# A change to a kernel

A Trainium2 kernel in raw Bass. Each change is traced through the code before it is run; then its result is given, and at the end why.

## The inputs

From the reference program:

~~~python
D_MODEL = 1024
BATCH = 1
SEQ = 256
DEPTH = 2
N_A_LAYERS = (DEPTH + 1) // 2
N_B_LAYERS = DEPTH // 2
N_DENSE = (DEPTH + 1) // 2
N_MOE = DEPTH // 2
MLA_HEADS = 8
QK_NOPE = 128
QK_ROPE = 64
V_HEAD = 128
Q_LORA = 384
KV_LORA = 256
ROPE_THETA = 10000.0
Q_BLOCK = 128
SWA_HEADS = 16
SWA_KV_HEADS = 2
SWA_HEAD_DIM = 64
WINDOW = 128
BLOCK = 128
REL_BUCKETS = 32
REL_MAX_DIST = 128
D_FF = 2816
N_EXPERTS = 8
TOP_K = 2
D_FF_EXPERT = 3584
EPS = 1e-6
NEG_INF = -1e30
kernel_name = "yoco_mla_swa_sink_t5_moe_trunk"
_drawn_inputs = setup_inputs
def setup_inputs(seed: int = 0) -> dict:
    key = jax.random.key(seed)
    ks = iter(jax.random.split(key, 40))
    f32 = jnp.float32
    def w(shape, fan_in):
        return jax.random.normal(next(ks), shape, f32) * (fan_in ** -0.5)
    def gain(shape):
        return 1.0 + 0.1 * jax.random.normal(next(ks), shape, f32)
    def small(shape, s=0.02):
        return s * jax.random.normal(next(ks), shape, f32)
    x = jax.random.normal(next(ks), (BATCH, SEQ, D_MODEL), f32)
    offset = jax.random.randint(next(ks), (BATCH, 1), 0, 1024, dtype=jnp.int32)
    positions = (offset + jnp.arange(SEQ, dtype=jnp.int32)[None, :]).astype(jnp.int32)
    kvw = SWA_KV_HEADS * SWA_HEAD_DIM
    return {
        "x": x,
        "positions": positions,
        "mla_w_in": w((N_A_LAYERS, D_MODEL, Q_LORA + KV_LORA + QK_ROPE), D_MODEL),
        "mla_g_q": gain((N_A_LAYERS, Q_LORA)),
        "mla_g_kv": gain((N_A_LAYERS, KV_LORA)),
        "mla_w_uq": w((N_A_LAYERS, Q_LORA, MLA_HEADS * (QK_NOPE + QK_ROPE)), Q_LORA),
        "mla_w_ukv": w((N_A_LAYERS, KV_LORA, MLA_HEADS * (QK_NOPE + V_HEAD)), KV_LORA),
        "mla_w_o": w((N_A_LAYERS, MLA_HEADS * V_HEAD, D_MODEL), MLA_HEADS * V_HEAD),
        "kv_g": gain((D_MODEL,)),
        "kv_w": w((D_MODEL, 2 * kvw), D_MODEL),
        "kv_b": small((2 * kvw,)),
        "swa_w_q": w((N_B_LAYERS, D_MODEL, SWA_HEADS * SWA_HEAD_DIM), D_MODEL),
        "swa_b_q": small((N_B_LAYERS, SWA_HEADS * SWA_HEAD_DIM)),
        "swa_sinks": small((N_B_LAYERS, SWA_HEADS), 0.5),
        "swa_w_o": w((N_B_LAYERS, SWA_HEADS * SWA_HEAD_DIM, D_MODEL), SWA_HEADS * SWA_HEAD_DIM),
        "swa_b_o": small((N_B_LAYERS, D_MODEL)),
        "rel_bias": small((REL_BUCKETS, SWA_HEADS), 0.5),
        "g_attn": gain((DEPTH, D_MODEL)),
        "g_ffn": gain((DEPTH, D_MODEL)),
        "ffn_w_gate": w((N_DENSE, D_MODEL, D_FF), D_MODEL),
        "ffn_w_up": w((N_DENSE, D_MODEL, D_FF), D_MODEL),
        "ffn_w_down": w((N_DENSE, D_FF, D_MODEL), D_FF),
        "moe_w_router": w((N_MOE, D_MODEL, N_EXPERTS), D_MODEL),
        "moe_w_gate": w((N_MOE, N_EXPERTS, D_MODEL, D_FF_EXPERT), D_MODEL),
        "moe_w_up": w((N_MOE, N_EXPERTS, D_MODEL, D_FF_EXPERT), D_MODEL),
        "moe_w_down": w((N_MOE, N_EXPERTS, D_FF_EXPERT, D_MODEL), D_FF_EXPERT),
        "g_final": gain((D_MODEL,)),
    }
def setup_inputs(seed=0):
    import zlib
    import numpy as np
    out = dict(_drawn_inputs(seed))
    spreads = {}
    factors = {'swa_b_q': 5.837, 'swa_sinks': 7.107}
    for name, (base, spread) in spreads.items():
        noise = np.random.default_rng([zlib.crc32(name.encode()), seed]).standard_normal(out[name].shape)
        drawn = base * np.exp(spread * noise) if base else spread * noise
        out[name] = __import__('jax').numpy.asarray(drawn.astype(out[name].dtype))
    for name, factor in factors.items():
        out[name] = (out[name] * factor).astype(out[name].dtype)
    return out
~~~

## The kernel

This version passes the check below. Parts that the changes do not touch are left out, as marked.

~~~python
from contextlib import ExitStack
import numpy as np
import concourse.bass as bass
from concourse import mybir
ALU = mybir.AluOpType
ACT = mybir.ActivationFunctionType
AX = mybir.AxisListType
F32 = mybir.dt.float32
F32R = mybir.dt.float32r
BF16 = mybir.dt.bfloat16
I32 = mybir.dt.int32
U32 = mybir.dt.uint32
P = 128
D = 1024
KD = D // P
S = 256
TT = S // P
EPS = 1e-6
# ... lines 19 to 31 left out
NE, DFE = 8, 3584
HALF_F = DFE // 2
CH = HALF_F // 4
TILES = HALF_F // P
Q = 32
SLOTS = 96
NARROW = 64
REST = SLOTS - NARROW
SWEEPS = -(-S // SLOTS)
ITEMS_MAX = NE * SWEEPS
# ... lines 42 to 48 left out
THIRDS = SLOTS // Q
LOOP_HEAD_AT = 144
C_ID, C_TRI, C_ONE, C_MLA, C_WIN, C_IOTA = 0, 128, 256, 384, 768, 1024
C_E8 = C_IOTA + SLOTS
# ... lines 53 to 57 left out
C_N = C_NEXT + SLOTS
# ... lines 59 to 66 left out
def constants():
# ... lines 68 to 77 left out
    c[:, C_IOTA:C_IOTA + SLOTS] = np.arange(SLOTS)
# ... lines 79 to 84 left out
    c[:, C_NEXT:C_NEXT + SLOTS] = np.arange(SLOTS) + 1
# ... lines 86 to 89 left out
class Semaphores:
    def __init__(self, sem):
# ... lines 92 to 114 left out
        self.rstd_ready = sem("rstd_ready")
        self.half_squares = sem("half_squares")
        self.eps_added = sem("eps_added")
        self.xn_ready = sem("xn_ready")
        self.xn_ready_a = sem("xn_ready_a")
        self.h_final = sem("h_final")
        self.gained_last = sem("gained_last")
        self.row_done = sem("row_done")
# ... lines 123 to 216 left out
        self.y_ready_a = sem("y_ready_a")
        self.y_ready_v = sem("y_ready_v")
# ... lines 219 to 227 left out
        self.sgt_ready = sem("sgt_ready")
        self.scat_mm = sem("scat_mm")
        self.h_added = sem("h_added")
def build(nc, x, positions, w_in, g_q, g_kv, w_uq, w_ukv, w_o, kv_g, kv_w, kv_b, swa_w_q, swa_b_q,
          swa_sinks, swa_w_o, swa_b_o, rel_bias, g_attn, g_ffn, f_gate, f_up, f_down, w_router,
          e_gate, e_up, e_down, g_final, consts, out):
    with ExitStack() as ctx:
# ... lines 235 to 241 left out
        ps = ctx.enter_context(nc.psum_tensor("ps", [P, 8, 512], F32))
# ... lines 243 to 245 left out
        h = sb("h", [P, TT, D])
        xn = sb("xn", [P, TT, D])
        xT = sb("xT", [P, KD, S])
# ... lines 249 to 255 left out
        stat = sb("stat", [P, 16])
# ... lines 257 to 269 left out
        ident = cst[:, C_ID:C_ID + P]
# ... lines 271 to 294 left out
        kT = xn[:].rearrange("p t n -> p (t n)").rearrange("p (k n) -> p k n", k=MH)
        v_rows = xT[:].rearrange("p k n -> p (k n)").rearrange("p (t n) -> p t n", t=TT)
# ... lines 297 to 305 left out
        xT_hi = over("xT_hi", [P, KD, S], "xT", 0)
# ... lines 307 to 314 left out
        bias1 = carve(AH * S, "p (k n) -> p k n", k=AH)
        onehot = sb("onehot", [P, 2, 3, P], BF16)
        assert used[0] <= 12288
        posq_i = sb("posq_i", [P, S], I32)
        posq = sb("posq", [P, S])
        posk_i = sb("posk_i", [P, 96], I32)
        posk = sb("posk", [P, 96])
        tabs_h = sb("tabs_h", [P, 2, 64])
        tabs = sb("tabs", [P, 64])
# ... lines 324 to 329 stand in the diff
        Q_BANK = (0, 5, 5, 5)
        SCORE_BANK, SOUT_BANK = (2, 3, 4, 7), 6
        def head_at(n):
            return 4 * (n // 4) + (0, 2, 1, 3)[n % 4]
        sqT = carve(G * S, "p (k n) -> p k n", k=G)
        skT = carve(S)
        sv = carve(TT * P, "p (t n) -> p t n", t=TT)
        spT = carve(4 * 3 * P, "p (k n) -> p k n", k=4)
        assert used[0] <= BIAS0
# ... lines 339 to 341 left out
        bo_row = xn[:, 0, :]
        used[0] = 0
        sel = carve(TT * SLOTS, "p (t n) -> p t n", t=TT)
        selg = carve(TT * SLOTS, "p (t n) -> p t n", t=TT)
        sgt = carve(TT * P, "p (t n) -> p t n", t=TT)
        xgT = carve(KD * SLOTS, "p (k n) -> p k n", k=KD)
        at_ysb = used[0]
        ysb = carve(D)
# ... lines 350 to 353 left out
        hhT = carve(2 * TILES * SLOTS, "p (a j n) -> p a j n", a=2, j=TILES)
# ... lines 355 to 357 left out
        gfin = xT2[:].rearrange("p k n -> p (k n)")[:, 0:D]
        assert at["xT2"] == at["xT"] + 4 * KD * S
        early_row = over("early_row", [P, PIECE], "xT", 0, F32)
# ... lines 361 to 390 left out
        units.append(("d", FCH - 1, 0, f_cols(FCH - 1) // P, D))
# ... lines 392 to 412 left out
        def ffn_piece(kind, c):
            name, n, last = "f%s%d" % (kind, c), f_cols(c), units_of(kind, c)[-1]
            if kind == "d":
                return (name, fd[:, 4 * c:4 * c + n // P, :], n // P, D, s.wlo_ready, last + 1)
            sem, count = (s.fgu_mm, 2) if name == "fg0" else (s.wlo_ready, last + 1)
# ... lines 418 to 423 left out
        stream += [
            ("kvw", kvw, KD, 256, s.sv_mm, 2),
            ("wq0", swq[:, 0:4, :], 4, D, s.sq_mm, 4),
            ("wq1", swq[:, 4:8, :], 4, D, s.sq_mm, 4),
# ... lines 428 to 452 left out
        pieces += [("d", half, part) for half in range(2) for part in range(TILES * D // PIECE)]
# ... lines 454 to 466 left out
        def piece_here(eng, i, m, first):
            if first and m in AHEAD_A:
                eng.wait_ge(s.ahead_loaded_a, 16 * len(AHEAD_A))
            elif first and m in AHEAD_B:
                eng.wait_ge(s.ahead_loaded_b, 16)
            elif first and m in AHEAD_C:
# ... lines 473 to 479 left out
        def down_row(r):
            c0 = (place(DOWN0, False) + D * r) % (LAPS * PIECE)
            return whole[:, c0:c0 + D]
        def down_pieces(r):
            return range(DOWN0 + D * r // PIECE, DOWN0 + (D * r + D - 1) // PIECE + 1)
        def last_down_row(m):
            return (PIECE * (m + 1 - DOWN0) - 1) // D
        def in_tail(r):
            return D * r + D > PIECE * (NP - DOWN0) - PIECE // 2
# ... lines 489 to 513 left out
        def _(sp):
            sp.dma_start(h[:, 0, :], x[0, 0:P, :]).then_inc(s.x_loaded0, 16)
            sp.dma_start(ident, consts[:, C_ID:C_ID + P]).then_inc(s.ident_loaded, 16)
            sp.dma_start(h[:, 1, :], x[0, P:2 * P, :]).then_inc(s.x_loaded1, 16)
            for n, (name, src, k, cols, _, _) in enumerate(stream):
                old = earlier_fill(n, slot_of[n])
                if old is not None:
                    sp.wait_ge(stream[old][4], stream[old][5])
                sp.dma_start(w_of(name), src).then_inc(slot_landed[slot_of[n]], 16)
                if name == "win_q":
                    sp.dma_start(cst[:, C_ID + P:C_N], consts[:, C_ID + P:C_N]).then_inc(s.consts_loaded, 16)
# ... lines 525 to 529 left out
            def room_for(i, m, first):
                if first and turn_of(m, True) < LAPS:
                    for sl in dense_under(m):
                        if sl >= 5:
                            sp.wait_ge(*used_up(NU - 1))
                        else:
                            sp.wait_ge(*stream[earlier_fill(DENSE, sl)][4:6])
                    return
                if not first and m < LAPS:
                    sp.wait_ge(s.down_mm, i * (2 * TILES) + (last_down_row(m + 2 * LAPS) + 2 - 2 * TILES))
# ... lines 540 to 545 left out
                if k < KD - 1:
                    sp.wait_ge(s.gu_read, i * (2 * KD - 2) + ((KD - 1) * (kind == "u") + k + 1))
                else:
                    sp.wait_ge(s.gate_mm if kind == "g" else s.up_mm, i * (2 * THIRDS) + 2 * THIRDS)
            def load_item(i, expert, first):
                for m in range(NP):
                    if first and m == 5:
                        sp.wait_ge(s.spT_mm, AH)
                        for ma, room in AHEAD_A.items():
                            sp.dma_start(room, piece_of_expert(ma, expert)).then_inc(s.ahead_loaded_a, 16)
                        sp.wait_ge(s.spv_mm, MH)
                        for ma, room in AHEAD_B.items():
                            sp.dma_start(room, piece_of_expert(ma, expert)).then_inc(s.ahead_loaded_b, 16)
                    if first and m == LAPS + 1:
                        sp.wait_ge(s.swo_mm, 4)
                        sp.wait_ge(s.router_mm, 2)
                        for ma, room in AHEAD_C.items():
                            sp.dma_start(room, piece_of_expert(ma, expert)).then_inc(s.ahead_loaded_c, 16)
# ... lines 564 to 566 left out
                    if m < NP - 1:
                        sp.dma_start(piece(m, first), piece_of_expert(m, expert)).then_inc(landing(m, first), 16)
                    else:
                        src, mid = piece_of_expert(m, expert), PIECE // 2
                        sp.dma_start(piece(m, first)[:, 0:mid], src[:, 0:mid]).then_inc(landing(m, first), 16)
                        sp.dma_start(piece(m, first)[:, mid:PIECE], src[:, mid:PIECE]).then_inc(s.tail_landed, 16)
            load_item(0, 0, True)
            sp.wait_ge(s.counts_ready, 1)
            sp.wait_ge(s.order_ready, 1)
            with sp.Fori(1, NE) as i:
                load_item(i, sp.value_load(order[0:1, bass.ds(i, 1)], min_val=0, max_val=NE - 1), False)
            items = sp.value_load(n_items[0:1, 0:1], min_val=NE, max_val=ITEMS_MAX)
            for sweep in range(1, SWEEPS):
                with sp.If(items > sweep * NE):
                    with sp.Fori(0, NE) as e:
                        load_item(e + sweep * NE, sp.value_load(order[0:1, bass.ds(e, 1)], min_val=0, max_val=NE - 1), False)
# ... lines 583 to 591 stand in the diff
        def _(pool):
            more = [
                (posq_i[:], positions[0:1, :].to_broadcast([P, S])),
                (kvb_row[:], kv_b[P:2 * P].rearrange("(a n) -> a n", a=1)),
                (wr[:, 0:KD, :], w_router[0].rearrange("(k p) e -> p k e", p=P)),
                (sinks_h[:], swa_sinks[0:1, :].to_broadcast([P, AH])),
            ]
            for kk in range(4):
                more.append((posk_i[32 * kk:32 * kk + 32, 0:64], positions[0:1, 64 * kk:64 * kk + 64].to_broadcast([32, 64])))
                more.append((posk_i[32 * kk:32 * kk + 32, 64:96], positions[0:1, 32 * kk:32 * kk + 32].to_broadcast([32, 32])))
            done = [0]
            def rstd(dst, src, n=1):
                done[0] += 1
                pool.wait_ge(s.ms_ready, done[0])
                nc.gpsimd.tensor_tensor(stat[:, dst:dst + n], stat[:, src:src + n], minus_half[:, 0:n], ALU.pow).then_inc(s.rstd_ready, 1)
            def rstd_rows():
                for t in range(TT):
                    rstd(4 + t, 2 + t)
            def rstd_of_halves(n, t):
                pool.wait_ge(s.half_squares, 4 * n + 2 * t + 1)
                nc.gpsimd.tensor_scalar(stat[:, 10 + t:11 + t], stat[:, 6 + t:7 + t], EPS, None, ALU.add).then_inc(s.eps_added, 1)
                rstd(4 + t, 2 + t)
            nc.gpsimd.memset(minus_half[:], -0.5).then_inc(s.pool_chain, 1)
            pool.wait_ge(s.pool_chain, 1)
            rstd_rows()
# ... lines 617 to 622 left out
            for kk in range(4):
                c = slice(AH * kk, AH * kk + AH)
# ... lines 625 to 631 left out
            for n in range(2):
                for t in range(TT):
                    rstd_of_halves(n, t)
            pool.wait_ge(s.sv_mm, 2)
            pool.dma_start(bo_row, swa_b_o[0:1, :].to_broadcast([P, D])).then_inc(s.rel_loaded, 16)
            pool.wait_ge(s.rel_loaded, 16 * 9)
            pool.wait_ge(s.xn_ready, 6)
            pool.wait_ge(s.xn_ready_a, 4)
            for t in range(TT):
                nc.gpsimd.tensor_tensor(h[:, t, :], h[:, t, :], bo_row, ALU.add).then_inc(s.bo_added, 1)
            pool.wait_ge(s.swo_mm, 2)
            for v in (slots[:, :, ITEMS_MAX:ITEMS_MAX + 1], ):
                nc.gpsimd.memset(v, -1.0).then_inc(s.cleared, 1)
            for v in (gates[:, :, ITEMS_MAX:ITEMS_MAX + 1], sgt[:]):
                nc.gpsimd.memset(v, 0.0).then_inc(s.cleared, 1)
# ... lines 647 to 654 stand in the diff
                act.activation(xn[:, t, :], h[:, t, :], ACT.Square, accum_out=stat[:, t:t + 1]).then_inc(s.ssq_ready, 1)
            loads = [
                (vecs[V_GA0:V_GA0 + 16, :], g_attn.rearrange("a (k n) -> (a k) n", n=P)),
                (vecs[V_GF0:V_GF0 + 16, :], g_ffn.rearrange("a (k n) -> (a k) n", n=P)),
                (vecs[V_KVG:V_KVG + 8, :], kv_g.rearrange("(k n) -> k n", n=P)),
                (vecs[V_GQ:V_GQ + 3, :], g_q[0].rearrange("(k n) -> k n", n=P)),
                (vecs[V_GKV:V_GKV + 2, :], g_kv[0].rearrange("(k n) -> k n", n=P)),
                (vecs[V_KVB:V_KVB + 1, :], kv_b[0:P].rearrange("(k n) -> k n", n=P)),
                (vecs[V_BQ:V_BQ + G, 0:HD], swa_b_q[0, 0:512].rearrange("(k n) -> k n", n=HD)),
# ... lines 664 to 668 left out
            def square_half(t, half, done, count, junk):
                act.wait_ge(done, count)
                act.activation(junk, h[:, t, half * 512:(half + 1) * 512], ACT.Square, scale=D ** -0.5,
                               accum_out=stat[:, 6 + 2 * half + t:7 + 2 * half + t]).then_inc(s.half_squares, 1)
            def mean_of_halves(n, t):
                act.wait_ge(s.half_squares, 4 * n + 2 * t + 2)
                act.wait_ge(s.eps_added, 2 * n + t + 1)
                act.activation(stat[:, 2 + t:3 + t], stat[:, 8 + t:9 + t], ACT.Identity, bias=stat[:, 10 + t:11 + t]).then_inc(s.ms_ready, 1)
            def scale_upper(n, t):
                act.wait_ge(s.rstd_ready, 5 + 2 * n + t)
                act.activation(xn[:, t, 512:D], h[:, t, 512:D], ACT.Copy, scale=stat[:, 4 + t:5 + t]).then_inc(s.xn_ready_a, 1)
# ... lines 680 to 688 left out
            for t in range(TT):
                act.wait_ge(s.latq_mm, t + 1)
                act.activation(cq[:, t, :], ps[:, 4 + t, 0:QL], ACT.Square, accum_out=stat[:, t:t + 1]).then_inc(s.ssq_ready, 1)
            for t in range(TT):
                act.wait_ge(s.latkv_mm, t + 1)
                act.activation(ckv[:, t, :], ps[:, 6 + t, 0:KVL], ACT.Square, accum_out=stat[:, 6 + t:7 + t]).then_inc(s.ssq_ready, 1)
# ... lines 695 to 700 left out
            for u in range(8):
                if u == 2:
                    act.wait_ge(s.cT_mm, 2)
                    for k in range(2):
                        act.activation(ckvT[:, k, :], ps[:, 0, k * S:(k + 1) * S], ACT.Copy, scale=gcol(V_GKV, k)).then_inc(s.ckvT_ready, 1)
# ... lines 706 to 717 left out
            for i in range(MH + 1):
                if i < MH:
                    act.wait_ge(s.negmax_ready, 2 * i + 2)
                    st = mstat[:, i, :]
                    act.activation(probs[:, i, 0:P], probs[:, i, 0:P], ACT.Exp, scale=MLA_SCALE, bias=st[:, 2:3],
                                   accum_out=st[:, 4:5]).then_inc(s.exp_ready, 1)
                    act.activation(probs[:, i, P:3 * P], probs[:, i, P:3 * P], ACT.Exp, scale=MLA_SCALE, bias=st[:, 3:4],
                                   accum_out=st[:, 5:6]).then_inc(s.exp_ready, 1)
# ... lines 726 to 730 left out
            def w_hi_part(q):
# ... lines 732 to 735 left out
                elif q >= 4:
# ... lines 737 to 740 left out
            for t in range(TT):
                for half in range(2):
                    square_half(t, half, s.h_attn0, 2 * t + half + 1, xn[:, t, half * 512:(half + 1) * 512])
                mean_of_halves(0, t)
# ... lines 745 to 764 left out
            for t in range(TT):
                for half in range(2):
                    square_half(t, half, s.fh_added, 4 * (FCH - 1) + 2 * t + half + 1, xn[:, t, half * 512:(half + 1) * 512])
                mean_of_halves(1, t)
# ... lines 769 to 779 left out
            def sexp(i):
# ... lines 781 to 783 left out
                act.activation(bias0[:, i, :], bias0[:, i, :], ACT.Exp, bias=sstat[:, 1, 0, i:i + 1],
                               accum_out=sstat[:, 4, 0, i:i + 1]).then_inc(s.sexp_ready, 1)
                act.activation(bias1[:, i, :], bias1[:, i, :], ACT.Exp, bias=sstat[:, 1, 1, i:i + 1],
                               accum_out=sstat[:, 4, 1, i:i + 1]).then_inc(s.sexp_ready, 1)
# ... lines 788 to 827 left out
            for t in range(TT):
                act.wait_ge(s.h_attn1, 2 * t + 2)
                act.activation(xn[:, t, :], h[:, t, :], ACT.Square, accum_out=stat[:, t:t + 1]).then_inc(s.ssq_ready, 1)
                act.wait_ge(s.ssq_ready, 7 + t)
                act.copy(xn[:, t, :], h[:, t, :]).then_inc(s.xn_ready, 1)
# ... lines 833 to 838 left out
            act.sem_inc(s.y_ready_a, 1)
            act.sem_inc(s.sgt_ready, 1)
            def upper_xgT(n):
                for j in range(4):
                    ins = act.activation(xgT[:, 4 + j, :], ps[:, GATHER_BANK + 1, j * SLOTS:(j + 1) * SLOTS], ACT.Copy, scale=gcol(V_GF1, 4 + j))
                ins.then_inc(s.xgT_ready_a, n)
            act.wait_ge(s.gath_first, 2)
            for j in range(4):
                ins = act.activation(xgT[:, j, :], ps[:, GATHER_BANK, j * SLOTS:(j + 1) * SLOTS], ACT.Copy, scale=gcol(V_GF1, j))
# ... lines 848 to 851 left out
            items = act.value_load(n_items[0:1, 0:1], min_val=NE, max_val=ITEMS_MAX)
            def act_item(i, narrow):
                n = 2 if narrow else THIRDS
                act.activation(stat[0:1, 12:13], cst[0:1, C_ONE:C_ONE + 1], ACT.Silu)
# ... lines 856 to 859 left out
                act.copy(sgt[0:SLOTS].rearrange("p t n -> p (t n)"), ps[0:SLOTS, 7, 0:S]).then_inc(s.sgt_ready, 1)
                act.wait_ge(s.gath_mm, i + 3)
                upper_xgT(1)
                act.wait_ge(s.down_mm, i * (2 * TILES) + (2 * TILES + 1))
                if narrow:
                    act.copy(ysb[0:NARROW, 0:512], ps[0:NARROW, DOWN_BANK, :]).then_inc(s.y_ready_a, 1)
                    return
                act.copy(ysb[NARROW:SLOTS, 512:1024], ps[SLOTS:P, DOWN_BANK, :]).then_inc(s.act_chain, 1)
                act.copy(ysb[0:SLOTS, 0:512], ps[0:SLOTS, DOWN_BANK, :]).then_inc(s.y_ready_a, 1)
            with act.Fori(0, items) as i:
                many = act.value_load(wide[0:1, bass.ds(i, 1)], min_val=0, max_val=1)
                with act.If(many > 0):
# ... lines 872 to 881 stand in the diff
            act.activation(xn[:, 1, 512:D], xn[:, 1, 512:D], ACT.Copy, scale=stat[:, 5:6]).then_inc(s.row_done_a, 1)
            act.wait_ge(s.row_done_a, 1)
            act.dma_start(orow[1][:, 512:D], xn[:, 1, 512:D]).then_inc(s.out_stored, 16)
        @block.tensor
        def _(pe):
            def rows_to_T(n, t, off):
                pe.wait_ge(s.xn_ready, 2 * n + t + 1)
                for k in range(KD):
                    if k == 4 and n >= 1:
                        pe.wait_ge(s.xn_ready_a, 2 * (n - 1) + t + 1)
                    mm = pe.transpose(ps[:, off + 2 * t + k // 4, (k % 4) * P:(k % 4 + 1) * P], xn[:, t, k * P:(k + 1) * P], ident)
# ... lines 893 to 896 left out
            pe.transpose(ps[:, 4, 0:V_N], vecs[:], ident[0:V_N, 0:V_N]).then_inc(s.vecT_mm, 1)
            rows_to_T(0, 1, 0)
            pe.wait_ge(s.vecT_ready, 1)
            def cq_T():
                pe.wait_ge(s.cq_ready, 2)
                for k in range(3):
                    for t in range(TT):
                        mm = pe.transpose(ps[:, k // 2, (k % 2) * S + t * P:(k % 2) * S + (t + 1) * P],
                                          cq[:, t, k * P:(k + 1) * P], ident)
                mm.then_inc(s.cT_mm, 1)
            for name, bank, n, sem in (("win_q", 4, QL, s.latq_mm), ("win_kv", 6, KVL + ROPE, s.latkv_mm)):
                weights_here(pe, name)
                w = w_of(name)
                for t in range(TT):
                    if (name, t) == ("win_kv", 1):
                        cq_T()
                    for k in range(KD):
                        if k % 4 == 0:
                            pe.wait_ge(s.xT_ready, 2 * t + 1 + k // 4)
                        mm = pe.matmul(ps[:, bank + t, 0:n], xT[:, k, t * P:(t + 1) * P], w[:, k, :],
# ... lines 917 to 919 left out
            for half in range(2):
                if half == 1:
                    pe.wait_ge(s.ckv_ready, 2)
                    for k in range(2):
                        for t in range(TT):
                            mm = pe.transpose(ps[:, 0, k * S + t * P:k * S + (t + 1) * P], ckv[:, t, k * P:(k + 1) * P], ident)
                    mm.then_inc(s.cT_mm, 1)
                    pe.wait_ge(s.krope_ready, 2)
                    for t in range(TT):
                        mm = pe.transpose(ps[:, 1, t * P:(t + 1) * P], kr[:, t, :], ident)
# ... lines 930 to 959 left out
            for k in range(4):
                for t in range(TT):
                    mm = pe.transpose(ps[:, 4 + k // 2, (k % 2) * S + t * P:(k % 2) * S + (t + 1) * P],
                                      qr[:, t, k * P:(k + 1) * P], ident)
# ... lines 964 to 986 left out
            def probs_T(i):
# ... lines 988 to 990 left out
                for b in range(3):
                    mm = pe.transpose(ps[:, 4 + i % 2, b * P:(b + 1) * P], probs[:, i, b * P:(b + 1) * P], ident)
# ... lines 993 to 1004 left out
            def wo_product(t, half, heads):
                out, c = ps[:, 2 * t + half, :], slice(t * P, (t + 1) * P)
# ... lines 1007 to 1036 left out
            def ffn_passes(out, lhs, rhs_hi, rhs_lo, nk, first, last, t):
                c = slice(t * P, (t + 1) * P)
# ... lines 1039 to 1042 left out
                for k in range(nk):
                    mm = pe.matmul(out, lhs[0][:, k, c], rhs_lo[:, k, :], start=False, stop=(last and k == nk - 1))
# ... lines 1045 to 1082 left out
            def ffn_T(c, t):
# ... lines 1084 to 1088 left out
                for j in range(f_cols(c) // P):
                    mm = pe.transpose(bank[:, j, :], fhh[:, t, j * P:(j + 1) * P], ident)
# ... lines 1091 to 1143 left out
            def sq_products(u):
# ... lines 1145 to 1148 left out
                for j in range(2):
                    g = 2 * u + j
                    for k in range(KD):
                        for v in range(KVH):
                            c0 = (v * G + g) * HD
                            mm = pe.matmul(ps[v * HD:(v + 1) * HD, Q_BANK[u], j * S:(j + 1) * S], wq[k // 4][:, k % 4, c0:c0 + HD],
                                           xT[:, k, :], start=(k == 0), stop=(k == KD - 1))
# ... lines 1156 to 1168 left out
            def sprobs_T(n):
# ... lines 1170 to 1173 left out
                pe.transpose(ps[:, n % 2, 0:P], bias0[:, i, :], ident)
                pe.transpose(ps[:, n % 2, P:2 * P], bias1[:, i, 0:P], ident)
                pe.transpose(ps[:, n % 2, 2 * P:3 * P], bias1[:, i, P:2 * P], ident).then_inc(s.spT_mm, 1)
            def spv(p):
# ... lines 1178 to 1183 left out
                for w, c0, p0, first, last in ((v0, 0, 0, True, True), (v0, P, P, True, False), (v1, P, 2 * P, False, True)):
                    for j in range(2):
                        mm = pe.matmul(o[64 * j:64 * j + 64, c0:c0 + P], w, spT[:, (2 * p + j) % 4, p0:p0 + P], start=first, stop=last)
# ... lines 1187 to 1190 left out
            def swo_product(n, tiles, first, last):
                t, half = n // 2, n % 2
                w = w_of("swo%d" % half)
                for k in tiles:
                    mm = pe.matmul(ps[:, SWO_BANK[n], :], soT[:, k, t * P:(t + 1) * P], w[:, k, :],
                                   start=(first and k == tiles[0]), stop=(last and k == tiles[-1]))
                if last:
# ... lines 1198 to 1246 left out
            def keep_busy(bank, n):
                pe.matmul(ps[:, bank, 0:n], ident, cst[:, 0:n], start=True, stop=True)
            def h_to_T(t, half):
                pe.wait_ge(s.h_attn1, 2 * t + half + 1)
                for j in range(4):
                    k = 4 * half + j
                    mm = pe.transpose(ps[:, HT_BANK[2 * t + half], j * P:(j + 1) * P], h[:, t, k * P:(k + 1) * P], ident)
                mm.then_inc(s.hT_mm, 1)
            def router(t, half):
                pe.wait_ge(s.hT_ready, 2 * t + half + 1)
                for k in range(4 * half, 4 * half + 4):
                    mm = pe.matmul(ps[:, 2, t * KD * NE:(t + 1) * KD * NE], xT[:, k, t * P:(t + 1) * P],
# ... lines 1259 to 1283 left out
            def gather(between=None):
                for k in range(KD):
                    if between and k == 5:
                        between()
                    for t in range(TT):
                        mm = pe.matmul(ps[:, GATHER_BANK + k // 4, (k % 4) * SLOTS:(k % 4 + 1) * SLOTS], xn[:, t, k * P:(k + 1) * P], sel[:, t, :],
# ... lines 1290 to 1293 left out
            def wide_step(bank, slots, left, right, first, last):
                thirds = [slots[:, 32 * j:32 * j + 32] for j in range(3)]
                for j in range(3):
                    pe.matmul(ps[32 * j:32 * j + 32, bank, :], thirds[j], left, start=first, stop=last)
                pe.matmul(ps[SLOTS:P, bank, :], thirds[2], right, start=first, stop=last)
                for j, cols in ((0, 0), (1, 0), (0, LASTQ), (1, LASTQ)):
                    q = 32 * j + cols // 4
                    mm = pe.matmul(ps[q:q + 32, bank + 1, 0:LASTQ], thirds[j], right[:, cols:cols + LASTQ], start=first, stop=last)
                return mm
            def products(i, kind, k, narrow, first_item):
# ... lines 1304 to 1311 left out
                first, last = k == 0, k == KD - 1
                for a in range(2):
                    for j in range(n):
                        if kind == "u" and first:
                            pe.wait_ge(s.sg_ready, i * (2 * THIRDS) + done_at(a, j, n))
                        lhs = xgT[:, k, Q * j:Q * j + Q]
                        for q in range(4):
                            c0 = (4 * a + q) * CH
                            mm = pe.matmul(ps[Q * q:Q * q + Q, bank_of(a, j), 0:CH], lhs, w[:, c0:c0 + CH], start=first, stop=last)
                        if last:
# ... lines 1322 to 1337 stand in the diff
                              start=True, stop=True).then_inc(s.scat_mm, 1)
            def scatter_T(i):
                pe.wait_ge(s.selg_ready, i * 2 + 3)
                pe.wait_ge(s.h_added, i * 4 + 5)
                pe.transpose(ps[0:SLOTS, 7, 0:P], selg[:, 0, :], ident)
                pe.transpose(ps[0:SLOTS, 7, P:2 * P], selg[:, 1, :], ident).then_inc(s.sgt_mm, 1)
            def down(i, half, j, narrow, first_item):
                r = half * TILES + j
                for m in down_pieces(r):
# ... lines 1347 to 1350 left out
                if r == 0:
                    pe.wait_ge(s.sgt_ready, i + 2)
# ... lines 1353 to 1355 left out
                first, last = r == 0, r == 2 * TILES - 1
                if narrow:
                    lhs = hhT[:, half, j, 0:NARROW]
                    pe.matmul(ps[0:NARROW, DOWN_BANK, :], lhs, w[:, 0:512], start=first, stop=last)
                    mm = pe.matmul(ps[64:64 + NARROW, DOWN_BANK + 1, :], lhs, w[:, 512:1024], start=first, stop=last)
                else:
                    mm = wide_step(DOWN_BANK, hhT[:, half, j, :], w[:, 0:512], w[:, 512:1024], first, last)
                mm.then_inc(s.down_mm, 1)
            for q in (s.down_mm, s.gath_mm, s.gath_first, s.sgt_mm, s.scat_mm):
# ... lines 1365 to 1372 left out
            items = found[0]
            def pe_item(i, narrow, first):
                for k in range(KD):
                    products(i, "g", k, narrow, first)
                    if k == 2:
                        scatter(i, 0, nothing=first)
                    if k == 4:
                        scatter(i, 1, nothing=first)
# ... lines 1381 to 1391 left out
            many = pe.value_load(wide[0:1, 0:1], min_val=0, max_val=1)
            with pe.If(many < 1):
                pe_item(0, True, True)
            with pe.Else():
                pe_item(0, False, True)
            with nc.Fori(1, items, engines=[mybir.EngineType.PE], hint_back_edge=True,
                         head_slot={mybir.EngineType.PE: LOOP_HEAD_AT}) as i:
                many = pe.value_load(wide[0:1, bass.ds(i, 1)], min_val=0, max_val=1)
                with pe.If(many < 1):
# ... lines 1401 to 1408 stand in the diff
            def link(ins):
                chain[0] += 1
                ins.then_inc(s.dve_chain, 1)
                dve.wait_ge(s.dve_chain, chain[0])
            squares, norms = [0], [0]
            def mean_squares(dst, src, width, n=1, tiles=1):
                squares[0] += tiles
                norms[0] += 1
                dve.wait_ge(s.ssq_ready, squares[0])
                dve.tensor_scalar(stat[:, dst:dst + n], stat[:, src:src + n], 1.0 / width, EPS, ALU.mult, ALU.add).then_inc(s.ms_ready, 1)
            def norm_rows(t, gain=None):
                mean_squares(2 + t, t, D)
                dve.wait_ge(s.rstd_ready, norms[0])
                if gain is None:
                    dve.tensor_scalar(xn[:, t, :], h[:, t, :], stat[:, 4 + t:5 + t], None, ALU.mult).then_inc(s.xn_ready, 1)
                else:
                    dve.scalar_tensor_tensor(out=xn[:, t, :], in0=h[:, t, :], scalar=stat[:, 4 + t:5 + t], in1=gain,
                                             op0=ALU.mult, op1=ALU.mult).then_inc(s.xn_ready, 1)
            def scale_lower(t):
                norms[0] += 1
                dve.wait_ge(s.rstd_ready, norms[0])
                dve.tensor_scalar(xn[:, t, 0:512], h[:, t, 0:512], stat[:, 4 + t:5 + t], None, ALU.mult).then_inc(s.xn_ready, 1)
# ... lines 1431 to 1440 left out
            def reduced(dst, quarter):
                link(dve.tensor_scalar(ang[:, 1], ang[:, 0], float(1 / TWO_PI), quarter, ALU.mult, ALU.add))
                link(dve.tensor_scalar(ang[:, 1], ang[:, 1], MAGIC, MAGIC, ALU.add, ALU.subtract))
                link(dve.scalar_tensor_tensor(out=ang[:, 2], in0=ang[:, 1], scalar=-C1, in1=ang[:, 0], op0=ALU.mult, op1=ALU.add))
                link(dve.scalar_tensor_tensor(out=ang[:, 2], in0=ang[:, 1], scalar=-C2, in1=ang[:, 2], op0=ALU.mult, op1=ALU.add))
                link(dve.scalar_tensor_tensor(out=ang[:, 2], in0=ang[:, 1], scalar=-C3, in1=ang[:, 2], op0=ALU.mult, op1=ALU.add))
                link(dve.tensor_scalar(ang[:, 2], ang[:, 2], quarter * TWO_PI, PI_LO, ALU.add, ALU.min))
# ... lines 1448 to 1451 left out
            evac_xT(0, 0, 0, xT, V_GA0)
            evac_xT(0, 1, 0, xT, V_GA0)
# ... lines 1454 to 1462 left out
            dve.wait_ge(s.rstd_ready, 3)
            for t in range(TT):
                dve.tensor_scalar(cq[:, t, :], ps[:, 4 + t, 0:QL], stat[:, 12 + t:13 + t], None, ALU.mult).then_inc(s.cq_ready, 1)
# ... lines 1466 to 1469 left out
            dve.wait_ge(s.rstd_ready, 4)
            for t in range(TT):
                dve.tensor_scalar(ckv[:, t, :], ps[:, 6 + t, 0:KVL], stat[:, 14 + t:15 + t], None, ALU.mult).then_inc(s.ckv_ready, 1)
            dve.wait_ge(s.sincos_ready, 2)
            for t in range(TT):
# ... lines 1475 to 1483 left out
                link(dve.tensor_tensor(krv[:, 0, HALF:ROPE], c, d, ALU.add))
# ... lines 1485 to 1491 left out
            for t in range(TT):
# ... lines 1493 to 1506 left out
                dve.tensor_tensor(o[:, :, HALF:ROPE], a, b, ALU.add).then_inc(s.qrope_ready, 1)
# ... lines 1508 to 1511 left out
            def mla_max(i):
                dve.wait_ge(s.score_mm, i + 1)
                st = mstat[:, i, :]
                dve.tensor_tensor(probs[:, i, :], ps[:, i % 4, 0:3 * P], cst[:, C_MLA:C_MLA + 3 * P], ALU.add).then_inc(s.s_ready, 1)
# ... lines 1516 to 1540 left out
            link(dve.tensor_scalar(posk[:], posk[:], cst[:, C_THR:C_THR + 1], None, ALU.add))
# ... lines 1542 to 1551 left out
            def add_out(n, mm, done, bank=(0, 1, 2, 3)):
                t, half = n // 2, n % 2
                dve.wait_ge(mm, n + 1)
                hv = h[:, t, half * 512:(half + 1) * 512]
                dve.tensor_tensor(hv, hv, ps[:, bank[n], :], ALU.add).then_inc(done, 1)
            def w_lo_part(q):
# ... lines 1558 to 1562 left out
                elif q >= 4:
                    dve.wait_ge(*used_up(q - 2))
                dve.tensor_tensor(lo, w, hi.bitcast(F32), ALU.subtract).then_inc(s.wlo_ready, 1)
            def evac_xT_split(t):
# ... lines 1567 to 1571 left out
                for b in range(2):
                    part = (slice(None), slice(4 * b, 4 * b + 4), slice(t * P, (t + 1) * P))
# ... lines 1574 to 1592 left out
            def bias_out(r):
                dve.wait_ge(s.bias_mm, r + 1)
                for dst, c0, nj, m, n in ((bias1, 0, 2, C_WIN, S), (bias0, 128, 1, C_WIN + P, P)):
# ... lines 1596 to 1598 left out
                    dve.tensor_tensor(o, src, mask.unsqueeze(3).to_broadcast([P, nj, 4, AH]), ALU.add).then_inc(s.bias_ready, 1)
# ... lines 1600 to 1613 left out
            def ffn_add(n):
                c, t, half, _ = downs[n]
                dve.wait_ge(s.fdown_mm, n + 1)
                hv = h[:, t, half * 512:(half + 1) * 512]
# ... lines 1618 to 1620 left out
                dve.tensor_tensor(hv, hv, ps[:, 5 + n % 2, :], ALU.add).then_inc(s.fh_added, 1)
# ... lines 1622 to 1648 left out
            evac_xT(2, 0, 0, xT, V_GA1)
            evac_xT(2, 1, 0, xT, V_GA1)
            def swa_scores(q):
                for i in range(4 * q, 4 * q + 4):
                    dve.wait_ge(s.sscore_mm, i + 1)
                    b = SCORE_BANK[i % 4]
                    dve.scalar_tensor_tensor(out=bias0[:, i, :], in0=ps[:, b, 0:P], scalar=SWA_SCALE, in1=bias0[:, i, :],
                                             op0=ALU.mult, op1=ALU.add).then_inc(s.ss_ready, 1)
                    dve.scalar_tensor_tensor(out=bias1[:, i, :], in0=ps[:, b, P:3 * P], scalar=SWA_SCALE, in1=bias1[:, i, :],
                                             op0=ALU.mult, op1=ALU.add).then_inc(s.ss_ready, 1)
                c = slice(4 * q, 4 * q + 4)
# ... lines 1660 to 1666 left out
            def swa_norm(q):
                c = slice(4 * q, 4 * q + 4)
                dve.wait_ge(s.sexp_ready, 8 * q + 8)
                dve.wait_ge(s.esink_ready, q + 1)
                link(dve.tensor_tensor(sstat[:, 6, :, c], sstat[:, 4, :, c], sstat[:, 3, :, c], ALU.add))
# ... lines 1672 to 1685 left out
            def evac_hT(t, half):
                dve.wait_ge(s.hT_mm, 2 * t + half + 1)
                src = ps[:, HT_BANK[2 * t + half], :].rearrange("p (k n) -> p k n", k=4)
                dve.tensor_copy(xT[:, 4 * half:4 * half + 4, t * P:(t + 1) * P], src).then_inc(s.hT_ready, 1)
# ... lines 1690 to 1694 left out
            mean_squares(2, 0, D)
# ... lines 1696 to 1698 left out
            mean_squares(3, 1, D)
            dve.wait_ge(s.cleared, 3)
            for q in (s.sel_ready, s.selg_ready, s.y_ready_v, s.xgT_ready_v, s.h_added):
# ... lines 1702 to 1714 left out
            dve.tensor_tensor(mask, o1, o2, ALU.add).then_inc(s.route_mask, 1)
            link(dve.tensor_tensor(z[:, :, 0:1], top[:, :, 1:2], top[:, :, 0:1], ALU.subtract))
            dve.wait_ge(s.rstd_ready, norms[0])
            dve.tensor_tensor(z[:, :, 0:1], z[:, :, 0:1], stat[:, 4:6].unsqueeze(2), ALU.mult).then_inc(s.gate_arg, 1)
            dve.wait_ge(s.route_cum_mm, 1)
            cum = rt[:, :, 64:72]
            link(dve.scalar_tensor_tensor(out=cum, in0=ps[:, 1, 0:TT * NE].rearrange("p (t n) -> p t n", t=TT), scalar=1.0, in1=mask,
                                          op0=ALU.add, op1=ALU.mult))
            for t in range(TT):
                dve.tensor_scalar(sel[:, t, :], cst[:, C_NEXT:C_NEXT + SLOTS], cum[:, t, 0:1], stat[:, 4 + t:5 + t], ALU.is_equal, ALU.mult).then_inc(s.sel_ready, 1)
# ... lines 1725 to 1729 left out
            def in_order(dst, v, n):
# ... lines 1731 to 1733 left out
                return dve.tensor_reduce(dst, part, AX.X, ALU.add)
            dve.tensor_reduce(top_count, counts, AX.X, ALU.max)
            link(dve.scalar_tensor_tensor(out=key, in0=counts, scalar=NARROW + 0.5, in1=cst[:, C_KEY:C_KEY + NE], op0=ALU.is_ge, op1=ALU.add))
            for w in range(1, SWEEPS):
                dve.tensor_scalar(more[:, w - 1:w], top_count, w * SLOTS + 0.5, float(NE), ALU.is_ge, ALU.mult)
            link(dve.tensor_tensor(below, key.unsqueeze(2).to_broadcast([P, NE, NE]), key.unsqueeze(1).to_broadcast([P, NE, NE]), ALU.is_gt))
            dve.tensor_reduce(rt[:, 0, 28:29], more, AX.X, ALU.add)
            link(dve.tensor_reduce(rank, below, AX.X, ALU.add))
            dve.tensor_scalar(n_items[:, 0:1], rt[:, 0, 28:29], float(NE), None, ALU.add)
# ... lines 1743 to 1745 left out
            for w in range(SWEEPS):
                wide_w = dve.tensor_scalar(wide[:, w * NE:(w + 1) * NE], placed, w * SLOTS + NARROW + 0.5, None, ALU.is_ge)
# ... lines 1748 to 1753 left out
            for w in range(SWEEPS):
                link(dve.tensor_scalar(slots[:, :, w * NE:(w + 1) * NE], moved[:, 1:3, :], -1.0 - w * SLOTS, None, ALU.add))
            dve.wait_ge(s.gate_exp, 1)
            link(dve.tensor_scalar(z[:, :, 2:3], z[:, :, 1:2], 1.0, None, ALU.add))
# ... lines 1758 to 1761 left out
            link(dve.tensor_tensor(g1, g1, o2, ALU.add))
# ... lines 1763 to 1765 left out
            iota = cst[:, C_IOTA:C_IOTA + SLOTS]
            items = dve.value_load(n_items[0:1, 0:1], min_val=NE, max_val=ITEMS_MAX)
            def add_rows(i, j, done=s.h_added):
                t, half = j // 2, j % 2
                dve.wait_ge(s.scat_mm, i * 4 + (j + 2))
                hv = h[:, t, half * 512:(half + 1) * 512]
                dve.tensor_tensor(hv, hv, ps[:, SCATTER_BANK[j], :], ALU.add).then_inc(done, 1)
            def dve_item(i, narrow):
                n = 2 if narrow else THIRDS
                for j in range(4):
                    add_rows(i, j)
# ... lines 1777 to 1780 left out
                for t in range(TT):
                    dve.tensor_scalar(sel[:, t, :], iota, slots[:, t, bass.ds(i + 1, 1)], stat[:, 4 + t:5 + t], ALU.is_equal, ALU.mult).then_inc(s.sel_ready, 1)
# ... lines 1783 to 1798 left out
                dve.tensor_tensor(xgT[:, 0:4, :], ps[:, GATHER_BANK, 0:4 * SLOTS].rearrange("p (k n) -> p k n", k=4),
                                  vecT[:, V_GF1:V_GF1 + 4].unsqueeze(2).to_broadcast([P, 4, SLOTS]), ALU.mult).then_inc(s.xgT_ready_v, 1)
                dve.wait_ge(s.down_mm, i * (2 * TILES) + (2 * TILES + 1))
                if narrow:
                    dve.tensor_copy(ysb[0:NARROW, 512:1024], ps[64:64 + NARROW, DOWN_BANK + 1, :]).then_inc(s.y_ready_v, 1)
                else:
                    dve.tensor_copy(ysb[0:NARROW, 512:768], ps[0:NARROW, DOWN_BANK + 1, 0:LASTQ]).then_inc(s.y_last, 1)
                    dve.tensor_copy(ysb[0:NARROW, 768:1024], ps[64:64 + NARROW, DOWN_BANK + 1, 0:LASTQ]).then_inc(s.y_ready_v, 1)
            with dve.Fori(0, items) as i:
                many = dve.value_load(wide[0:1, bass.ds(i, 1)], min_val=0, max_val=1)
                with dve.If(many > 0):
# ... lines 1810 to 1825 stand in the diff
def kernel(**inputs):
    import concourse.bacc as bacc
    from concourse.bass_utils import run_bass_kernel_spmd
    nc = bacc.Bacc("TRN2", target_bir_lowering=False, num_devices=1)
    arrays, args = {}, []
    for name in _INS:
        a = np.ascontiguousarray(inputs[name])
        arrays["in_" + name] = a
        args.append(nc.dram_tensor("in_" + name, a.shape, mybir.dt.from_np(a.dtype), kind="ExternalInput").ap())
    arrays["consts"] = constants()
    args.append(nc.dram_tensor("consts", (P, C_N), F32, kind="ExternalInput").ap())
    args.append(nc.dram_tensor("out_0", (1, S, D), F32, kind="ExternalOutput").ap())
# ... lines 1838 to 1840 left out
~~~

## The check

Each version is built for the chip and then run in the instruction-level simulator with its race detector on. The run must end, and the outputs must be finite and agree with the reference within bounds. A version can fail by a data race, a semaphore race, a deadlock, NaN or inf, wrong values, a read of memory that it has not written, or a refusal by the build. The simulator fills memory that was never written with NaN and refuses most reads of bytes that still belong to an earlier tile.

## Change 1, to the kernel above

~~~diff
--- before.py
+++ after.py
@@ -324,6 +324,7 @@
         tab_parts = sb("tab_parts", [P, 3, 64], BF16)
         used[0] = 0
         SCATTER_BANK = (6, 7, 6, 7)
+        LAST_BANK = (0, 1, 2, 3)
         SWO_BANK = (5, 3, 4, 7)
         HT_BANK = (0, 1, 6, 0)
         GATHER_BANK, DOWN_BANK = 4, 6
@@ -583,9 +584,9 @@
                 with sp.Else():
                     sp.nop()
             rows = out[0].rearrange("(t p) d -> t p d", p=P)
-            sp.wait_ge(s.row_done, 1)
+            sp.wait_ge(s.row_done, 2)
             sp.dma_start(rows[0], xn[:, 0, :]).then_inc(s.out_stored, 16)
-            sp.wait_ge(s.row_done, 2)
+            sp.wait_ge(s.row_done, 3)
             sp.dma_start(rows[1][:, 0:512], xn[:, 1, 0:512]).then_inc(s.out_stored, 16)
             sp.wait_ge(s.out_stored, 48)
         @block.gpsimd
@@ -647,8 +648,7 @@
             rstd_rows()
             pool.wait_ge(s.gu_read, KD - 1 + 6)
             pool.dma_start(gfin, g_final.rearrange("(a n) -> a n", a=1).to_broadcast([P, D])).then_inc(s.rel_loaded, 16)
-            rstd_of_halves(2, 0)
-            rstd_of_halves(2, 1)
+            rstd_rows()
         @block.scalar
         def _(act):
             def squares(t):
@@ -872,10 +872,14 @@
                     act_item(i, False)
                 with act.Else():
                     act_item(i, True)
-            for t in range(TT):
-                for half in range(2):
-                    square_half(t, half, s.h_final, 2 * t + half + 1, xT[:].rearrange("p k n -> p (k n)")[:, half * 512:(half + 1) * 512])
-                mean_of_halves(2, t)
+            junk = xT[:].rearrange("p (j k) n -> p j (k n)", j=4)
+            for j in range(3):
+                square_half(j // 2, j % 2, s.h_final, j + 1, junk[:, j, :])
+                if j == 1:
+                    mean_of_halves(2, 0)
+            act.wait_ge(s.gained_last, 1)
+            act.activation(junk[:, 3, :], ps[:, LAST_BANK[3], :], ACT.Square, scale=D ** -0.5, accum_out=stat[:, 9:10]).then_inc(s.half_squares, 1)
+            mean_of_halves(2, 1)
             orow = out[0].rearrange("(t p) d -> t p d", p=P)
             act.wait_ge(s.gained_last, 1)
             act.wait_ge(s.rstd_ready, 12)
@@ -1322,16 +1326,14 @@
                             mm.then_inc(s.gate_mm if kind == "g" else s.up_mm, step_of(a, j, n))
                 if not last:
                     mm.then_inc(s.gu_read, 1)
-            def scatter(i, t, last=False, nothing=False):
+            def scatter(i, t, nothing=False):
                 if t == 0:
                     pe.wait_ge(s.y_ready_a, i + 1)
                     pe.wait_ge(s.y_ready_v, i + 1)
                     pe.wait_ge(s.sgt_ready, i + 1)
                 for half in range(2):
                     j = 2 * t + half
-                    if t == 1 and last:
-                        pe.wait_ge(s.h_final, half + 1)
-                    elif t == 1:
+                    if t == 1:
                         pe.wait_ge(s.h_added, i * 4 + (half + 2))
                     pe.matmul(ps[:, SCATTER_BANK[j], :], sgt[0:SLOTS, t, :],
                               cst[0:SLOTS, 0:512] if nothing else ysb[0:SLOTS, half * 512:(half + 1) * 512],
@@ -1401,8 +1403,15 @@
                     pe_item(i, True, False)
                 with pe.Else():
                     pe_item(i, False, False)
-            scatter(items, 0, True)
-            scatter(items, 1, True)
+            pe.wait_ge(s.h_added, items * 4 + 1)
+            pe.matmul(ps[:, LAST_BANK[3], :], ident, h[:, 1, 512:D], start=True, stop=False)
+            pe.wait_ge(s.y_ready_a, items + 1)
+            pe.wait_ge(s.y_ready_v, items + 1)
+            pe.wait_ge(s.sgt_ready, items + 1)
+            for j in range(4):
+                t, half = j // 2, j % 2
+                pe.matmul(ps[:, LAST_BANK[j], :], sgt[0:SLOTS, t, :], ysb[0:SLOTS, half * 512:(half + 1) * 512],
+                          start=(j < 3), stop=True).then_inc(s.scat_mm, 1)
         @block.vector
         def _(dve):
             chain = [0]
@@ -1810,16 +1819,28 @@
                     dve_item(i, False)
                 with dve.Else():
                     dve_item(i, True)
-            for j in range(4):
-                add_rows(items, j, s.h_final)
             dve.wait_ge(s.rel_loaded, 16 * 10)
-            dve.wait_ge(s.h_final, 4)
-            dve.tensor_tensor(xn[:, 1, 512:D], h[:, 1, 512:D], gfin[:, 512:D], ALU.mult).then_inc(s.gained_last, 1)
-            for t, c in ((0, slice(0, D)), (1, slice(0, 512))):
-                norms[0] += 1
-                dve.wait_ge(s.rstd_ready, norms[0])
+            def with_eps(t):
+                dve.wait_ge(s.half_squares, 8 + 2 * t + 1)
+                dve.tensor_scalar(stat[:, 10 + t:11 + t], stat[:, 6 + t:7 + t], EPS, None, ALU.add).then_inc(s.eps_added, 1)
+            def out_rows(t, c):
                 dve.scalar_tensor_tensor(out=xn[:, t, c], in0=h[:, t, c], scalar=stat[:, 4 + t:5 + t], in1=gfin[:, c],
                                          op0=ALU.mult, op1=ALU.mult).then_inc(s.row_done, 1)
+            for j in range(3):
+                t, half = j // 2, j % 2
+                dve.wait_ge(s.scat_mm, items * 4 + (j + 2))
+                hv = h[:, t, half * 512:(half + 1) * 512]
+                dve.tensor_tensor(hv, hv, ps[:, LAST_BANK[j], :], ALU.add).then_inc(s.h_final, 1)
+            with_eps(0)
+            dve.wait_ge(s.scat_mm, items * 4 + 5)
+            dve.tensor_tensor(xn[:, 1, 512:D], ps[:, LAST_BANK[3], :], gfin[:, 512:D], ALU.mult).then_inc(s.gained_last, 1)
+            dve.wait_ge(s.h_final, 3)
+            dve.wait_ge(s.rstd_ready, 11)
+            out_rows(0, slice(0, 512))
+            with_eps(1)
+            out_rows(0, slice(512, D))
+            dve.wait_ge(s.rstd_ready, 12)
+            out_rows(1, slice(0, 512))
 _INS = ["x", "positions", "mla_w_in", "mla_g_q", "mla_g_kv", "mla_w_uq", "mla_w_ukv", "mla_w_o", "kv_g", "kv_w", "kv_b",
         "swa_w_q", "swa_b_q", "swa_sinks", "swa_w_o", "swa_b_o", "rel_bias", "g_attn", "g_ffn", "ffn_w_gate", "ffn_w_up",
         "ffn_w_down", "moe_w_router", "moe_w_gate", "moe_w_up", "moe_w_down", "g_final"]
~~~

### Trace

1. The hunks, in order.
 - `LAST_BANK = (0, 1, 2, 3)` names four PSUM banks.
 - SP: the `row_done` thresholds go from 1, 2 to 2, 3.
 - Pool: two `rstd_of_halves(2, t)` calls become `rstd_rows()`, so Pool no longer writes stat 10 and 11 or increments `eps_added` there.
 - ACT: junk widens to four 512-column parts of `xT`; three squares read `h`, and the fourth reads PSUM bank 3 after `gained_last`.
 - PE: `scatter` loses `last`.
 - PE tail: an identity product of `h[:, 1, 512:D]` opens bank 3, then four scatter products go to banks 0 to 3.
 - DVE tail: three adds to `h`, two `with_eps`, the gain product from bank 3, and three `out_rows`.

2. PE counts. `scat_mm` is in the list `for q in (s.down_mm, s.gath_mm, s.gath_first, s.sgt_mm, s.scat_mm)`, whose body is left out. The loop's wait `i * 4 + (j + 2)` fits a starting value of 1 and four increments per item. With items = 8 the loop leaves 33; the tail gives 34, 35, 36, 37. DVE waits `items * 4 + (j + 2)` = 34, 35, 36 for j = 0 to 2, then `items * 4 + 5` = 37. These match.

3. Does PE read `h[:, 1, 512:D]` too early? `h_added` is also in a list of primed semaphores, and `scatter_T` waits `i * 4 + 5`, which for i = 7 is 33. The new `pe.wait_ge(s.h_added, items * 4 + 1)` is also 33, so all four adds of the last trip are done. Those adds cover the item before the last. The last item's product is what the tail matmuls add. No later instruction writes that quarter of `h`, because the DVE loop is now `range(3)`. Nothing is missing or counted twice.

4. Is the accumulation in bank 3 sound? The opener has `start=True, stop=False`, then j = 0, 1, 2 go to other banks with `start=True`, then j = 3 has `start=False, stop=True`. The Trainium skill's PSUM page says `first_mm` clears only the bank of its own output, on the quadrants written. Banks 0 to 2 therefore leave bank 3's bits set. Both writers cover 128 partitions and 512 columns, so j = 3 adds everywhere. `out = ident.T @ h` is `h`, with K = 128 and N = 512. `h` and `ident` already meet as operands in `h_to_T`, and `sgt` already meets fp32 `cst` in `scatter(nothing=...)`.

5. Could banks 0 to 3 still be in use by the last item? `bank_of` is left out. Any gate or up result must be evacuated on its way into `hhT` before the last `down` step reads it, and PE issues the tail after that step. PE writes land in program order. Banks 4 and 5 hold the gather, and 6 and 7 the down product. The opener runs before the `y_ready` waits, but it touches neither 6 nor 7. The data flow closes this question, though the wait lines between are not all printed.

6. Removed waits: `scatter(items, 1, True)` waited on `h_final` because banks 6 and 7 were reused. The four tail products now have separate banks, so no reuse remains. `y_ready_a`, `y_ready_v` and `sgt_ready` at items + 1 are restated before the four products, guarding `ysb` and `sgt`.

7. Bank 3 readers. DVE reads it after `scat_mm` 37 and increments `gained_last`. ACT's square of bank 3 follows `act.wait_ge(s.gained_last, 1)`, so the two never read it together and the PE write is ordered transitively. While PE writes bank j + 1, DVE may read bank j, which is a different bank.

8. Half sums. Columns follow `6 + 2 * half + t`: (0,0) is 6, (0,1) is 8, (1,0) is 7, (1,1) is 9. The hand-written `stat[:, 9:10]` is correct. `half_squares` enters at 8 from two earlier rounds of four, giving 9, 10, 11, 12. `with_eps(0)` waits 9 and reads 6; `with_eps(1)` waits 11 and reads 7. `mean_of_halves(2, t)` waits 10 and 12, reading 8 and 9 with bias 10 and 11. All agree.

9. `eps_added`: Pool gives 1 to 4 and DVE gives 5 and 6. The means wait `2 * n + t + 1` = 5 and 6. Is there a mix of increments from two engines? Pool's four are consumed by ACT's `mean_of_halves(1, 1)`, long before the DVE tail, so no wait can be met by the wrong one.

10. `rstd_ready`: rows give 1 and 2, the latents 3 and 4 (DVE waits 3 and 4), halves 5 to 8 (as `scale_upper` needs), `rstd_rows` 9 and 10, and the new `rstd_rows` 11 and 12. It reads stat 2 and 3, writes 4 and 5, and waits `ms_ready` 11 and 12. DVE's literal 11 and 12 and ACT's 12 fit.

11. Is there a cycle? PE's four products wait on nothing from the tail. DVE adds j = 0, 1, 2, then waits for square 9, which needs only `h_final` 1. ACT's mean for t = 0 needs `eps_added` 5, given by then. DVE next gives `gained_last` and waits `rstd_ready` 11, which needs that mean and Pool only. ACT squares j = 2 on `h_final` 3, then bank 3, then waits `eps_added` 6. DVE reaches `with_eps(1)` after its first `out_rows`. `rstd_ready` 12 follows. The chain terminates.

12. Do the writes to `xn` or to stat 4 overtake readers? Gather matmuls read `xn` and precede the tail products on PE. DVE's first `xn` write comes after `scat_mm` 37. The `sel` builds that read stat 4 feed those gathers, and Pool's rewrite of stat 4 depends on `h_final`, hence on later `scat_mm` values. `out_rows(0, ...)` reads `h[:, 0]` after DVE's own `h_final` 3 wait, so the same-engine read after write is guarded.

13. Junk: `p (j k) n -> p j (k n)` with j = 4 gives k = 2, n = 256, hence 512 columns each, filling exactly `xT`'s 2048. `gfin` begins at `xT2`, at `at["xT"] + 4 * KD * S`, just past it. `early_row` starts at `xT` and serves the first item only; its PE reads precede the tail products. The parts are disjoint, so there are no mutual overwrites.

14. Stores: `row_done` becomes 1 and 2 after the halves of row block 0, and 3 after the lower half of block 1. SP's 2 and 3 match, and three stores reach `out_stored` 48. ACT's scaling of `xn[:, 1, 512:D]` keeps its `gained_last` and `rstd_ready` 12 waits. `gfin` is guarded by `rel_loaded` 160 before its first read. Each DVE instruction has at most one PSUM tensor input.

15. Weighing: every changed count agrees and no bank is shared between engines at once. The riskiest access is the early identity product into bank 3 with its split accumulation group; `pe.wait_ge(s.h_added, items * 4 + 1)` and the bank-local clear close it. The residue is the unseen `bank_of` and evacuation lines. The forecast is that the check passes.

Verdict before the run: it passes the check (chance of passing: 88 in 100).

### Result

The version passed the check. It also gave the right result on a Trainium2 chip.

## Why change 1 passed

A near version failed with a data race:

~~~text
PsumBankConflict: PSUM bank conflict (core 0): Activation READ(ps) and the earlier DVE READ(ps) both use PSUM bank 3, partitions 0-31, and nothing orders them: the earlier instruction is DVE instruction #722 and engine Activation is only synchronized with DVE instructions through #721.
Prior Instruction I-7324 : DVE TensorTensor wait:S[scat_mm]>=R[DVE_tmp_7321] out=[dt.float32@xn_set+1536:[[2048, 128], [1, 512]]] in=[dt.float32@ps_set+1536:[[4096, 128], [1, 512]], dt.float32@xT2_set+512:[[2048, 128], [1, 512]]] op=AluOpType.mult  update:S[gained_last]++1
[cut]
~~~

From that version to this one:

~~~diff
--- before.py
+++ after.py
@@ -878,5 +878,5 @@
                 if j == 1:
                     mean_of_halves(2, 0)
-            act.wait_ge(s.scat_mm, items * 4 + 5)
+            act.wait_ge(s.gained_last, 1)
             act.activation(junk[:, 3, :], ps[:, LAST_BANK[3], :], ACT.Square, scale=D ** -0.5, accum_out=stat[:, 9:10]).then_inc(s.half_squares, 1)
             mean_of_halves(2, 1)
~~~

The likeliest break is bank 3. Two engines read it in the tail: DVE in the `tensor_tensor` that multiplies `ps[:, LAST_BANK[3], :]` by `gfin[:, 512:D]`, and ACT in the hand-written square into `stat[:, 9:10]`. For the contents of that bank both need only PE's last product, `scat_mm` at `items * 4 + 5`.

The near version had ACT wait for exactly that. PE then released both readers together and nothing ordered one against the other. The message names the pair: an Activation read of bank 3 and I-7324, the DVE TensorTensor that updates `gained_last`. It adds that Activation was synchronized with DVE only through #721, one instruction short of #722; #721 is likely the `with_eps(0)` behind `eps_added`.

In this version `act.wait_ge(s.gained_last, 1)` waits for that DVE read to complete, so the square follows both it and, transitively, the product. That wait is the only line that differs.

The rule comes from the message, and the Trainium skill's PSUM page agrees: two engines on one bank and 32-partition quadrant collide, reads against reads included.

The rest holds by count: PE opens bank 3 after `h_added` reaches `items * 4 + 1`, and j = 3 accumulates with `start=(j < 3)`.

The trace in hindsight. The forecast was right. Step 7 decided it: it names both readers of bank 3 and quotes the `gained_last` wait, which the near version lacked before the square. Step 15 ranks the early identity product as the riskiest access, while the near run shows the pair in step 7 as a real conflict when unordered.

The recount agrees: `scat_mm` 34 to 37, `half_squares` 9 to 12, `eps_added` 5 and 6, `rstd_ready` 11 and 12, `row_done` 2 and 3.

Steps 2 and 3 assume semaphores start at 1, and step 5 leans on `bank_of`; those lines are left out. The pass settles these doubts in the simulator, and the chip run gave the right result.

To carry over. When a change lets a second engine read a PSUM bank directly, in a 32-partition quadrant that another engine also reads, check that one reader's wait follows the other reader's completion and not only the matmul that both readers wait for, since two engines' unordered reads of one bank and quadrant also collide.
